# A change to a kernel

A Trainium2 kernel in raw Bass. Each change is traced through the code before it is run; then its result is given, and at the end why.

## The inputs

From the reference program:

~~~python
D_MODEL = 2048
BATCH = 1
SEQ = 256
DEPTH = 2
HEAD_DIM = 128
N_Q_HEADS = 8
N_KV_HEADS = 2
GQA_GROUP = N_Q_HEADS // N_KV_HEADS
N_MEM_HEADS = 4
MEM_TOKENS = 256
SGU_GROUPS = 4
SGU_CHUNK = 128
Q_BLOCK = 128
GRID_W = 64
ROPE_THETA = 10000.0
N_BRANCH = 3
EPS = 1e-6
D_FF = -(-8 * D_MODEL // (3 * 256)) * 256
SGU_WIDTH = SGU_GROUPS * HEAD_DIM
Q_WIDTH = N_Q_HEADS * HEAD_DIM
KV_WIDTH = N_KV_HEADS * HEAD_DIM
MEM_WIDTH = N_MEM_HEADS * HEAD_DIM
GATE_WIDTH = N_BRANCH * D_MODEL
IN_WIDTH = 2 * SGU_WIDTH + Q_WIDTH + 2 * KV_WIDTH + MEM_WIDTH + GATE_WIDTH
SPLIT_IDX = [2 * SGU_WIDTH,
             2 * SGU_WIDTH + Q_WIDTH,
             2 * SGU_WIDTH + Q_WIDTH + KV_WIDTH,
             2 * SGU_WIDTH + Q_WIDTH + 2 * KV_WIDTH,
             2 * SGU_WIDTH + Q_WIDTH + 2 * KV_WIDTH + MEM_WIDTH]
kernel_name = "hybrid_gated_sgu_gqa_memxattn_encoder"
_drawn_inputs = setup_inputs
def setup_inputs(seed: int = 0) -> dict:
    key = jax.random.key(seed)
    ks = jax.random.split(key, 24)
    f32 = jnp.float32
    def nrm(k, shape, fan_in):
        return jax.random.normal(k, shape, f32) * (fan_in ** -0.5)
    def gain(k, shape):
        return 1.0 + 0.05 * jax.random.normal(k, shape, f32)
    L = DEPTH
    return {
        "x": jax.random.normal(ks[0], (BATCH, SEQ, D_MODEL), f32),
        "mem": jax.random.normal(ks[1], (BATCH, MEM_TOKENS, D_MODEL), f32),
        "norm_mix": gain(ks[2], (L, D_MODEL)),
        "w_in": nrm(ks[3], (L, D_MODEL, IN_WIDTH), D_MODEL),
        "gate_b": 0.01 * jax.random.normal(ks[4], (L, N_BRANCH, D_MODEL), f32),
        "sgu_norm": gain(ks[5], (L, HEAD_DIM)),
        "sgu_w": nrm(ks[6], (L, SGU_GROUPS, SGU_CHUNK, SGU_CHUNK), SGU_CHUNK),
        "sgu_b": 1.0 + 0.05 * jax.random.normal(ks[7], (L, SGU_GROUPS, SGU_CHUNK), f32),
        "q_norm": gain(ks[8], (L, HEAD_DIM)),
        "k_norm": gain(ks[9], (L, HEAD_DIM)),
        "mem_norm": gain(ks[10], (L, D_MODEL)),
        "w_mem_kv": nrm(ks[11], (L, D_MODEL, 2 * MEM_WIDTH), D_MODEL),
        "mq_norm": gain(ks[12], (L, HEAD_DIM)),
        "mk_norm": gain(ks[13], (L, HEAD_DIM)),
        "w_br_sgu": nrm(ks[14], (L, SGU_WIDTH, D_MODEL), SGU_WIDTH),
        "w_br_attn": nrm(ks[15], (L, Q_WIDTH, D_MODEL), Q_WIDTH),
        "w_br_mem": nrm(ks[16], (L, MEM_WIDTH, D_MODEL), MEM_WIDTH),
        "w_out": nrm(ks[17], (L, D_MODEL, D_MODEL), D_MODEL),
        "norm_ffn": gain(ks[18], (L, D_MODEL)),
        "w_gate_up": nrm(ks[19], (L, D_MODEL, 2 * D_FF), D_MODEL),
        "w_down": nrm(ks[20], (L, D_FF, D_MODEL), D_FF),
    }
def setup_inputs(seed=0):
    import zlib
    import numpy as np
    out = dict(_drawn_inputs(seed))
    spreads = {}
    factors = {'gate_b': 8.0,
     'q_norm': 8.0,
     'k_norm': 8.0,
     'mem_norm': 8.0,
     'mq_norm': 8.0,
     'mk_norm': 8.0}
    for name, (base, spread) in spreads.items():
        noise = np.random.default_rng([zlib.crc32(name.encode()), seed]).standard_normal(out[name].shape)
        drawn = base * np.exp(spread * noise) if base else spread * noise
        out[name] = __import__('jax').numpy.asarray(drawn.astype(out[name].dtype))
    for name, factor in factors.items():
        out[name] = (out[name] * factor).astype(out[name].dtype)
    return out
~~~

## The kernel

This version passes the check below. Parts that the changes do not touch are left out, as marked.

~~~python
from contextlib import ExitStack
import numpy as np
import concourse.bass as bass
from concourse import mybir
F32 = mybir.dt.float32
F32R = mybir.dt.float32r
I32 = mybir.dt.int32
ALU = mybir.AluOpType
ACT = mybir.ActivationFunctionType
AX_X = mybir.AxisListType.X
P = 128
DEPTH = 2
D = 2048
SEQ = 256
TB = SEQ // P
HD = 128
N_Q, N_KV, N_MEM = 8, 2, 4
GROUP = N_Q // N_KV
N_HEADS = N_MEM + N_Q
SGU_G = 4
D_FF = 5632
N_BRANCH = 3
EPS = 1e-6
GRID_W = 64
ROPE_THETA = 10000.0
SCALE = float(HD) ** -0.5
COLS = 512
KT = D // P
UNIT_KT = 4
HALF_KT = 2
UNIT = UNIT_KT * COLS
HALF = HALF_KT * COLS
NC = D // COLS
FULL = KT // HALF_KT
RAW_SLOTS = 4
DMA_RING = 2048
SPLIT_SLOTS = 4
ACT_GROUPS = D_FF // COLS
PART = 4
LAST = ACT_GROUPS - 2 * PART
SQ = 32
QUADS = P // SQ
MEMROW_UNIT, XT_UNIT, X_UNIT = RAW_SLOTS + 2, RAW_SLOTS + 3, 3 * RAW_SLOTS
TR_Y0 = 6 + NC
PARTS = ((0, PART), (PART, PART), (2 * PART, LAST))
WARM_UP = 5
SEED = float(0x5F3759DF)
def units_of(w, chunk):
    k = w.shape[0] // (UNIT_KT * P)
    return (w[:, chunk * COLS:(chunk + 1) * COLS].reshape(k, UNIT_KT, P, COLS)
            .transpose(0, 2, 1, 3).reshape(k, P, UNIT))
# ... lines 52 to 74 left out
N_UNITS = (2 * KT + 6 * KT + 3 * NC * KT + NC * (4 + 4 + 8) + NC * KT + 2 * ACT_GROUPS * KT
           + NC * D_FF // P) // UNIT_KT
MEM_UNIT = N_UNITS - 3 * NC * PART
FFN_ORDER = [("a", 0)]
# ... lines 79 to 82 left out
FFN_ACC = {name: (2, 0, 1)[i % 3] for i, name in enumerate(FFN_ORDER)}
LAST_ACC = FFN_ACC[len(PARTS) - 1, NC - 1]
V_MEM, V_MIX, V_FFN, V_MQ, V_MK, V_SGUB = 0, KT, 2 * KT, 3 * KT, 3 * KT + 1, 3 * KT + 2
N_VEC = V_SGUB + SGU_G
class Counts:
    def __init__(self):
        self.n = {}
    def add(self, name, k=1):
        self.n[name] = self.n.get(name, 0) + k
    def at(self, name, more=0, times=1):
        return self.n.get(name, 0) * times + more
def trunk(nc, weights, x_in, xT_in, mem_in, memT_in, vecs_in, gains_in, sguT_in, rope_in, bias_in, out):
    with ExitStack() as ctx:
        def sb(name, shape, dt=F32):
            return ctx.enter_context(nc.sbuf_tensor(name, shape, dt))
        def psum(name, shape):
            return ctx.enter_context(nc.psum_tensor(name, shape, F32))
        def sem(name):
            return ctx.enter_context(nc.semaphore(name))
        raw = sb("raw", [P, RAW_SLOTS, UNIT])
        w_hi = sb("w_hi", [P, SPLIT_SLOTS, HALF], F32R)
        w_lo = sb("w_lo", [P, SPLIT_SLOTS, HALF], F32R)
        a_hi = sb("a_hi", [P, KT, SEQ], F32R)
        a_lo = sb("a_lo", [P, KT, SEQ], F32R)
        b_hi = sb("b_hi", [P, KT, SEQ], F32R)
        b_lo = sb("b_lo", [P, KT, SEQ], F32R)
        x = sb("x", [P, TB, D])
        y = sb("y", [P, TB * D])
        rows = sb("rows", [P, 6, TB, COLS])
        mem_v = sb("mem_v", [P, TB, COLS])
        mem_kT = sb("mem_kT", [P, N_MEM, SEQ])
        mem_qT = sb("mem_qT", [P, N_MEM, SEQ])
        kT = sb("kT", [P, N_KV, SEQ])
        qT = sb("qT", [P, N_Q, SEQ])
        prob_b = sb("prob_b", [P, TB, SEQ])
        rope = sb("rope", [P, 2, TB, HD])
        turns = sb("turn", [P, 4, TB, HD])
        vecs_all = sb("vecs_all", [P, DEPTH, N_VEC])
        ident = sb("ident", [P, P])
        bias = sb("bias", [P, 2, COLS])
        stats = sb("stats", [P, 112])
        R_U, R_V, R_KV, R_MQ, R_Q = 0, 1, 2, 3, 4
        R_MK, R_TMP = R_Q, R_Q + 1
        y_rows = y[:, :].rearrange("p (t n) -> p t n", t=TB)
        xT = x[:, :, :].rearrange("p t d -> p (t d)").rearrange("p (k s) -> p k s", k=KT)
        memT = y[:, :].rearrange("p (k s) -> p k s", k=KT)
        mem_rows = rows[:, 0:4, :, :].rearrange("p a t n -> p (a t n)").rearrange("p (t n) -> p t n", t=TB)
        v_rows = rows[:, R_KV, :, N_KV * HD:COLS]
        sguT = qT[:, 0:2, :].rearrange("p a b -> p (a b)")
        gains = qT[:, 2:4, :].rearrange("p a b -> p (a b)")[:, 0:3 * HD]
        rs_mem, rs_x, rs_ffn = stats[:, 0:2], stats[:, 2:4], stats[:, 4:6]
        ss_mem, ss_x, ss_sum = stats[:, 6:8], stats[:, 8:10], stats[:, 10:12]
        ss_ffn = stats[:, 12:20].rearrange("p (t c) -> p t c", t=TB)
        ss, rs, newton, guess = stats[:, 20:28], stats[:, 28:36], stats[:, 36:44], stats[:, 44:52]
        q_scale = stats[:, 52:76].rearrange("p (g t h) -> p g t h", g=3, t=TB)
        top = stats[:, 76:80].rearrange("p (b t) -> p b t", t=TB)
        low = stats[:, 80:84].rearrange("p (b t) -> p b t", t=TB)
        den = stats[:, 84:88].rearrange("p (b t) -> p b t", t=TB)
        inv = stats[:, 88:92].rearrange("p (b t) -> p b t", t=TB)
        roles = [((a_hi, a_lo), (b_hi, b_lo)), ((b_hi, b_lo), (a_hi, a_lo))]
        acc = [psum(f"acc{i}", [P, TB, COLS]) for i in range(3)]
        tr = psum("tr", [P, 4, SEQ])
        scores = acc[2]
        pT_ps = tr[:, 0:2, :]
        oT_ps = tr[:, 2:4, :]
        raw_loaded = [sem(f"raw_loaded{s}") for s in range(RAW_SLOTS)]
        hi_ready, lo_ready, half_used = sem("hi_ready"), sem("lo_ready"), sem("half_used")
        taken = [sem(f"taken{i}") for i in range(3)]
        tr_done, tr_free = sem("tr_done"), sem("tr_free")
        op_hi = sem("op_hi")
        mem_ready, head_ready = sem("mem_ready"), sem("head_ready")
        rows_ready = sem("rows_ready")
        sig_ready = sem("sig_ready")
        sgu_done, sums_done, rs_ready = sem("sgu_done"), sem("sums_done"), sem("rs_ready")
        mem_loaded = [sem(f"mem_loaded{s}") for s in range(FULL)]
        second_loaded = [sem(f"second_loaded{s}") for s in range(RAW_SLOTS)]
        quarter_loaded, first_hi, first_ready = sem("quarter_loaded"), sem("first_hi"), sem("first_ready")
        first_op = sem("first_op")
        tail_ready = sem("tail_ready")
        xT_loaded, h_ready = sem("xT_loaded"), sem("h_ready")
        x_loaded, memrow_loaded = sem("x_loaded"), sem("memrow_loaded")
        vecs_loaded, rope_loaded, layer_loaded = sem("vecs_loaded"), sem("rope_loaded"), sem("layer_loaded")
        bias_loaded, bias_used = [sem("bias_loaded0"), sem("bias_loaded1")], sem("bias_used")
        ident_ready = sem("ident_ready")
        scored, low_ready, exp_done = sem("scored"), sem("low_ready"), sem("exp_done")
        inv_ready, prob_ready = sem("inv_ready"), sem("prob_ready")
        pT_done, pT_ready, oT_done = sem("pT_done"), sem("pT_ready"), sem("oT_done")
        stored, x_final = sem("stored"), sem("x_final")
        load_step = sem("load_step")
        def prob(a):
            return rows[:, R_U, :, 0:SEQ] if a % 2 == 0 else prob_b[:, :, :]
        def probT(a):
            return rows[:, R_MQ, a % 2, :].rearrange("p (k s) -> p k s", k=TB)
        def head_kt(a):
            return SGU_G + a
        def columns(c):
            return slice(c * COLS, (c + 1) * COLS) if isinstance(c, int) else bass.ds(c * COLS, COLS)
        def kts(j):
            return slice(4 * j, 4 * j + 4) if isinstance(j, int) else bass.ds(j * 4, 4)
# ... lines 182 to 185 left out
            def load_memory(s):
                kt = slice(s * HALF_KT, (s + 1) * HALF_KT)
                sp.dma_start(memT[:, kt, :], memT_in[:, kt, :]).then_inc(mem_loaded[s], 16)
            def load_unit(u):
                s = u % RAW_SLOTS
                sp.wait_ge(lo_ready, 2 * (u - RAW_SLOTS) + 2)
                sp.dma_start(raw[:, s, :], stream[u]).then_inc(raw_loaded[s], 16)
# ... lines 193 to 223 left out
        def _(pool):
# ... lines 225 to 230 left out
            def load_bias(k, layer):
                pool.wait_ge(bias_used, n.at("bias", 1))
                pool.sem_inc(load_step, 1)
                pool.dma_start(bias[:, k % 2, :], bias_in[layer, k:k + 1, :].to_broadcast([P, COLS])
                               ).then_inc(bias_loaded[k % 2], 16)
                n.add("bias")
            def scale_head(a):
                pool.wait_ge(inv_ready, n.at("head", 1))
                pool.tensor_tensor(prob(a), prob(a), inv[:, a % 2, :].unsqueeze(2).to_broadcast([P, TB, SEQ]),
                                   ALU.mult).then_inc(prob_ready, 1)
                n.add("head")
            pool.wait_ge(half_used, FULL)
# ... lines 243 to 258 left out
        def _(pe):
            n = Counts()
            def half(acc_i, hi, lo, kt, first, last):
                at = n.at("half")
                slot = at % SPLIT_SLOTS
# ... lines 264 to 283 left out
                n.add("half")
            def chunk(acc_i, hi, lo, halves=FULL, kt=0, first=0, upto=None, need=()):
                if first == 0:
                    pe.wait_ge(taken[acc_i], n.at(f"acc{acc_i}", 1))
                    n.add(f"acc{acc_i}")
                for h in range(first, halves if upto is None else upto):
                    if h in need:
                        pe.wait_ge(tr_free, n.at("tr", 1 - need[h]))
                    half(acc_i, hi, lo, kt + h * HALF_KT, h == 0, h == halves - 1)
            def transposes(src, blocks=4):
                pe.wait_ge(tr_free, n.at("tr", 1))
                for b in range(blocks):
                    for t in range(TB):
                        tp = pe.transpose(tr[:, b, t * P:(t + 1) * P], src(b, t), ident[:, :])
                tp.then_inc(tr_done, 1)
                n.add("tr")
            def rows_at(r):
                return lambda b, t: rows[:, r, t, b * HD:(b + 1) * HD]
            def x_at(c):
                return lambda b, t: x[:, t, c * COLS + b * P:c * COLS + (b + 1) * P]
            def y_at(c):
                return lambda b, t: y_rows[:, t, c * COLS + b * P:c * COLS + (b + 1) * P]
            def wait_rows():
                n.add("rows")
                pe.wait_ge(rows_ready, n.at("rows"))
            def wait_taken(acc_i):
                pe.wait_ge(taken[acc_i], n.at(f"acc{acc_i}", 1))
            def head_scores(a):
                if a >= 2:
                    pe.wait_ge(exp_done, n.at("head", -1))
                for t in range(TB):
                    tok = slice(t * P, (t + 1) * P)
                    if a < N_MEM:
                        q_, k_ = mem_qT[:, a, tok], mem_kT[:, a, :]
                    else:
                        q_, k_ = qT[:, a - N_MEM, tok], kT[:, (a - N_MEM) // GROUP, :]
                    mm = pe.matmul(scores[:, a % 2, t * SEQ:(t + 1) * SEQ], q_, k_, start=True, stop=True)
                mm.then_inc(scored, 1)
                n.add("head")
            def head_turn(a):
                pe.wait_ge(prob_ready, n.at("turned", 1))
                if a == 0:
                    pe.wait_ge(tr_free, n.at("tr", 1))
                else:
                    pe.wait_ge(pT_ready, n.at("turned"))
# ... lines 329 to 351 left out
            for layer in range(DEPTH):
                A, B = roles[layer]
# ... lines 354 to 360 left out
                for h in range(FULL):
                    chunk(1, *B, first=h, upto=h + 1)
                    if layer > 0 and h in (1, 4):
                        wait_taken(LAST_ACC)
                        transposes(x_at(2 + h // 4))
                if layer == 0:
                    for h in range(0, FULL, 2):
                        pe.wait_ge(h_ready, h // 2 + 1)
                        chunk(2, *A, first=h, upto=h + 2)
                else:
                    chunk(2, *A, need={0: 3, 2: 2, 4: 1, 6: 0})
                chunk(1, *A)
                n.add("tr")
                chunk(0, *A, upto=6)
                wait_rows()
                for g in range(SGU_G):
                    mm = pe.matmul(acc[2][:, g // 2, g % 2 * SEQ:(g % 2 + 1) * SEQ],
                                   sguT[:, g * P:(g + 1) * P], rows[:, R_V, :, g * HD:(g + 1) * HD],
                                   start=True, stop=True)
                mm.then_inc(sgu_done, 1)
                chunk(0, *A, first=6)
                chunk(1, *A, upto=1)
                wait_rows()
                transposes(rows_at(R_U))
                chunk(1, *A, first=1)
                chunk(0, *A, upto=2)
                wait_rows()
                transposes(rows_at(R_KV), N_KV)
                chunk(0, *A, first=2, upto=4)
                wait_taken(1)
                transposes(rows_at(R_MQ))
                chunk(0, *A, first=4)
                chunk(1, *A, upto=7)
                wait_rows()
                transposes(rows_at(R_Q))
                chunk(1, *A, first=7)
                for i in range(NC * UNIT_KT):
                    for h in range(i % 4 * 2, i % 4 * 2 + 2):
                        chunk(i // 4 % 2, *A, first=h, upto=h + 1)
                        if i == 3 and h == 6:
                            wait_rows()
                            transposes(rows_at(R_Q + 1))
                    if 0 <= i - 1 < N_HEADS:
                        head_scores(i - 1)
                    if 0 <= i - 3 < N_HEADS:
                        head_turn(i - 3)
                    if 0 <= i - 4 < N_HEADS:
                        head_values(i - 4)
                chunk(0, *A, upto=FULL - 1)
                pe.wait_ge(head_ready, n.at("valued"))
                pe.wait_ge(exp_done, n.at("head"))
                chunk(0, *A, first=FULL - 1)
                for _ in range(NC - 1):
                    chunk(1, *A)
                    chunk(0, *B, halves=2)
# ... lines 416 to 420 left out
                chunk(0, *B, halves=2)
                n.add("tr")
                chunk(1, *B, halves=2, kt=4)
                pe.wait_ge(rows_ready, n.at("rows"))
                transposes(y_at(1))
                chunk(2, *B, halves=4, kt=8, upto=2)
# ... lines 427 to 460 left out
        def _(act):
            n = Counts()
            act.dma_start(vecs_all[:, :, :], vecs_in).then_inc(vecs_loaded, 16)
            for s in range(2):
                kt = slice(s * HALF_KT, (s + 1) * HALF_KT)
                act.dma_start(memT[:, kt, :], memT_in[:, kt, :]).then_inc(mem_loaded[s], 16)
            def split(halves):
                for _ in range(halves):
                    h = n.n.get("half", 0)
                    slot, part = h // 2 % RAW_SLOTS, h % 2
                    if part == 0:
                        act.wait_ge(raw_loaded[slot], 16 * (h // (2 * RAW_SLOTS) + 1))
                    elif h < 2 * RAW_SLOTS:
                        act.wait_ge(second_loaded[slot], 16)
                    if h >= SPLIT_SLOTS:
                        act.wait_ge(half_used, h - SPLIT_SLOTS + 1)
                    act.activation(w_hi[:, h % SPLIT_SLOTS, :], raw[:, slot, part * HALF:(part + 1) * HALF],
                                   ACT.Copy).then_inc(hi_ready, 1)
                    n.add("half")
            def chunk_done(lead):
                act.wait_ge(half_used, n.at("half", -lead))
            def wait_tr():
                n.add("tr")
                act.wait_ge(tr_done, n.at("tr"))
            def op_gain(hi, kt0, gain):
                wait_tr()
                for k in range(kt0, kt0 + 4):
                    last = act.activation(hi[:, k, :], tr[:, k - kt0, :], ACT.Copy,
                                          scale=vecs_all[:, layer, gain + k:gain + k + 1])
                last.then_inc(op_hi, 1)
            def op_first(kt0):
                for k in range(kt0, kt0 + 4):
                    last = act.activation(a_hi[:, k, :], xT[:, k, :], ACT.Copy,
                                          scale=vecs_all[:, 0, V_MIX + k:V_MIX + k + 1])
                last.then_inc(op_hi, 1)
            def op_mem(of, s):
                act.wait_ge(mem_loaded[s], 16 * (of + 1))
                for kt in range(s * HALF_KT, (s + 1) * HALF_KT):
                    last = act.activation(roles[of][1][0][:, kt, :], memT[:, kt, :], ACT.Copy,
                                          scale=vecs_all[:, of, V_MEM + kt:V_MEM + kt + 1])
                last.then_inc(op_hi, 1)
            def op_plain(hi):
                wait_tr()
                act.activation(hi, tr[:, :, :], ACT.Copy).then_inc(op_hi, 1)
            def turn_out(dst, scale=1.0, blocks=4):
                wait_tr()
                act.activation(dst, tr[:, 0:blocks, :], ACT.Copy, scale=scale).then_inc(tr_free, 1)
            def take_out(acc_i, r, func):
                chunk_done(4)
                for t in range(TB):
                    last = act.activation(rows[:, r, t, :], acc[acc_i][:, t, :], func, scale=rs_x[:, t:t + 1])
                last.then_inc(taken[acc_i], 1)
                n.add(f"acc{acc_i}")
            def wait_taken(acc_i):
                n.add(f"acc{acc_i}")
                act.wait_ge(taken[acc_i], n.at(f"acc{acc_i}", 1))
            def head_exp(a):
                act.wait_ge(low_ready, n.at("head", 1))
                if a >= 2:
                    act.wait_ge(pT_done, n.at("head", -1))
                for t in range(TB):
                    last = act.activation(prob(a)[:, t, :], scores[:, a % 2, t * SEQ:(t + 1) * SEQ], ACT.Exp,
                                          bias=low[:, a % 2, t:t + 1],
                                          scale=q_scale[:, a // 4, t, a % 4:a % 4 + 1],
                                          accum_out=den[:, a % 2, t:t + 1])
                last.then_inc(exp_done, 1)
                n.add("head")
            def head_pT(a):
                act.wait_ge(pT_done, n.at("pT", 1))
                if a >= 2:
                    act.wait_ge(oT_done, n.at("pT", -1))
                act.activation(probT(a), pT_ps, ACT.Copy).then_inc(pT_ready, 1)
                n.add("pT")
            def head_out(a):
                act.wait_ge(oT_done, n.at("oT", 1))
                act.activation(m_hi[:, head_kt(a), :], oT_ps[:, a % 2, :], ACT.Copy).then_inc(op_hi, 1)
                n.add("oT")
            def row_sums(src, t, out_):
                return act.activation(mem_rows[:, t, :], src[:, t, :], ACT.Square, accum_out=out_[:, t:t + 1])
            for layer in range(DEPTH):
                (h_hi, h_lo), (m_hi, m_lo) = roles[layer]
                if layer == 0:
                    act.wait_ge(ident_ready, 1)
                    act.activation(stats[:, 110:111], prob_b[:, 0, 0:1], ACT.Copy)
                    act.wait_ge(raw_loaded[0], 16)
                    act.activation(w_hi[:, 0, 0:COLS], raw[:, 0, 0:COLS], ACT.Copy).then_inc(first_hi, 1)
                    act.wait_ge(vecs_loaded, 16)
                    act.wait_ge(mem_loaded[0], 16)
                    for kt in range(HALF_KT):
                        act.activation(b_hi[:, kt, :], memT[:, kt, :], ACT.Copy,
                                       scale=vecs_all[:, 0, V_MEM + kt:V_MEM + kt + 1]).then_inc(op_hi, 1)
                    act.wait_ge(quarter_loaded, 16)
                    act.activation(w_hi[:, 0, COLS:HALF], raw[:, 0, COLS:HALF], ACT.Copy).then_inc(hi_ready, 1)
                    n.add("half")
                    for s in range(1, FULL):
# ... lines 556 to 577 left out
                else:
# ... lines 579 to 590 left out
                    split(3)
                    n.add("acc0")
                    split(1)
                    op_gain(h_hi, 12, V_MIX)
                    split(7)
                    n.add("acc1")
                    split(4)
                act.wait_ge(rs_ready, n.at("layer", 1, 2))
                take_out(2, R_U, ACT.Gelu)
                split(3 if layer == 0 else 4)
                split(2)
                turn_out(mem_kT[:, :, :], vecs_all[:, layer, V_MK:V_MK + 1])
                split(2)
                take_out(1, R_V, ACT.Gelu)
                split(4)
                n.add("acc0")
                split(5)
                op_plain(m_hi[:, 0:SGU_G, :])
                split(3)
                n.add("acc1")
                split(6)
                turn_out(kT[:, :, :], blocks=N_KV)
                split(2)
                turn_out(mem_qT[:, :, :], vecs_all[:, layer, V_MQ:V_MQ + 1])
                split(4)
                take_out(0, R_Q, ACT.Copy)
                split(4)
                for s in range((NC + 1) * FULL):
                    split(1)
                    if s == 2:
                        turn_out(qT[:, 0:4, :])
                    if s == 3:
                        take_out(1, R_Q + 1, ACT.Copy)
                    if s == 10:
                        turn_out(qT[:, 4:8, :])
                    if s % 2 == 0 and 0 <= (s - 8) // 2 < N_HEADS:
                        head_exp((s - 8) // 2)
                    if s % 2 == 1 and 0 <= (s - 11) // 2 < N_HEADS:
                        head_pT((s - 11) // 2)
                    if s % 2 == 1 and 0 <= (s - 13) // 2 < N_HEADS:
                        head_out((s - 13) // 2)
                n.add("acc0", NC // 2)
                n.add("acc1", NC // 2)
                def gates(c):
                    split(5)
                    wait_taken(0)
                    act.activation(rows[:, R_U, :, :], rows[:, R_U, :, :], ACT.Sigmoid)
                    act.activation(y_rows[:, :, columns(c)], y_rows[:, :, columns(c)], ACT.Sigmoid
                                   ).then_inc(sig_ready, 1)
                    split(7)
                    wait_taken(1)
                    act.activation(rows[:, R_V, :, :], rows[:, R_V, :, :], ACT.Sigmoid).then_inc(sig_ready, 1)
                    n.add("acc0")
                    n.add("acc1")
                    n.add("acc2")
                for c in range(NC - 1):
# ... lines 647 to 670 left out
                def sigmoid_inner(j):
                    split(4)
                    chunk_done(4)
                    for t in range(TB):
                        last = act.activation(rows[:, R_U, t, :], acc[FFN_ACC["a", j]][:, t, :], ACT.Sigmoid,
                                              scale=rs_ffn[:, t:t + 1])
                    last.then_inc(sig_ready, 1)
                    split(4)
# ... lines 679 to 700 left out
        def _(dve):
# ... lines 702 to 705 left out
            def split(halves):
                for _ in range(halves):
                    h = n.n.get("half", 0)
                    slot, part = h // 2 % RAW_SLOTS, h % 2
                    dve.wait_ge(hi_ready, n.at("half", 1))
                    dve.tensor_tensor(w_lo[:, h % SPLIT_SLOTS, :], raw[:, slot, part * HALF:(part + 1) * HALF],
                                      w_hi[:, h % SPLIT_SLOTS, :].bitcast(F32), ALU.subtract).then_inc(lo_ready, 1)
                    n.add("half")
            def chunk_done(lead=4):
                dve.wait_ge(half_used, n.at("half", -lead))
            def wait_hi():
                n.add("op")
                dve.wait_ge(op_hi, n.at("op"))
            def op_gain(hi, lo, kt0, gain):
                wait_hi()
                for k in range(kt0, kt0 + 4):
                    last = dve.scalar_tensor_tensor(out=lo[:, k, :], in0=tr[:, k - kt0, :],
                                                    scalar=vecs_all[:, layer, gain + k:gain + k + 1],
                                                    in1=hi[:, k, :].bitcast(F32), op0=ALU.mult, op1=ALU.subtract)
                last.then_inc(tr_free, 1)
            def op_first(kt0):
                wait_hi()
                for k in range(kt0, kt0 + 4):
                    last = dve.scalar_tensor_tensor(out=a_lo[:, k, :], in0=xT[:, k, :],
                                                    scalar=vecs_all[:, 0, V_MIX + k:V_MIX + k + 1],
                                                    in1=a_hi[:, k, :].bitcast(F32), op0=ALU.mult, op1=ALU.subtract)
                last.then_inc(h_ready, 1)
            def op_mem(of, s):
                wait_hi()
                hi, lo = roles[of][1]
                for kt in range(s * HALF_KT, (s + 1) * HALF_KT):
                    last = dve.scalar_tensor_tensor(out=lo[:, kt, :], in0=memT[:, kt, :],
                                                    scalar=vecs_all[:, of, V_MEM + kt:V_MEM + kt + 1],
                                                    in1=hi[:, kt, :].bitcast(F32), op0=ALU.mult, op1=ALU.subtract)
                last.then_inc(mem_ready, 1)
            def rows_of(r):
                return rows[:, r, :, :]
            def x_of(c):
                return x[:, :, columns(c)]
            def turn(of, part):
                if part == 0:
                    dve.drain()
                    dve.wait_ge(tr_free, n.at("tr", 1))
                    n.add("tr")
                for pq in range(QUADS):
                    src = of[pq * SQ:(pq + 1) * SQ, :, :].rearrange("p t (k f i) -> p t k f i", f=QUADS, i=SQ)
                    dst = tr[part * SQ:(part + 1) * SQ, :, :].rearrange("p k (t q i) -> p t k q i", t=TB, q=QUADS)
                    last = dve.transpose(dst[:, :, :, pq, :], src[:, :, :, part, :])
                if part == QUADS - 1:
                    last.then_inc(tr_done, 1)
            def op_plain(kt):
                wait_hi()
                dve.tensor_tensor(m_lo[:, kt, :], tr[:, :, :], m_hi[:, kt, :].bitcast(F32), ALU.subtract
                                  ).then_inc(tr_free, 1)
            def rsqrt(out_, sums, width, times=None):
                m = out_.shape[-1]
                v, g, b = newton[:, 0:m], out_, guess[:, 0:m]
                dve.tensor_scalar(v, sums, 1.0 / width, EPS, ALU.mult, ALU.add)
                dve.drain()
                dve.tensor_scalar(b.bitcast(I32), v.bitcast(I32), 1, None, ALU.logical_shift_right)
                dve.drain()
                dve.tensor_scalar(g.bitcast(I32), b.bitcast(I32), -1.0, SEED, ALU.mult, ALU.add)
                for _ in range(3):
                    dve.drain()
                    dve.scalar_tensor_tensor(out=b, in0=g, scalar=-0.5, in1=g, op0=ALU.mult, op1=ALU.mult)
                    dve.drain()
                    dve.tensor_tensor(b, b, v, ALU.mult)
                    dve.drain()
                    last = dve.scalar_tensor_tensor(out=g, in0=b, scalar=1.5, in1=g, op0=ALU.add, op1=ALU.mult)
                if times is not None:
                    dve.drain()
                    last = dve.tensor_scalar(g, g, times, None, ALU.mult)
                return last
            def by_head(r, heads=4):
                return rows[:, r, :, 0:heads * HD].rearrange("p t (h d) -> p t h d", h=heads)
            def head_sums(r, tmp, heads=4):
                dve.tensor_tensor(by_head(tmp, heads), by_head(r, heads), by_head(r, heads), ALU.mult)
                dve.drain()
                dve.tensor_reduce(ss[:, 0:TB * heads].rearrange("p (t h) -> p t h", h=heads), by_head(tmp, heads),
                                  AX_X, ALU.add)
                dve.drain()
            def head_norm(r, heads=4):
                by = rs[:, 0:TB * heads].rearrange("p (t h) -> p t h", h=heads).unsqueeze(3)
                return dve.tensor_tensor(by_head(r, heads), by_head(r, heads),
                                         by.to_broadcast([P, TB, heads, HD]), ALU.mult)
            def rotate(r, tmp, tmp2, which, heads, blocks=range(TB)):
                for t in blocks:
                    src = rows[:, r, t, 0:heads * HD]
                    dst = rows[:, tmp2, t, 0:heads * HD].rearrange("p (h a f i) -> p h a f i", h=heads, a=2, f=2)
                    parts = src.rearrange("p (h a f i) -> p h a f i", h=heads, a=2, f=2)
                    dve.tensor_tensor(rows[:, tmp, t, 0:heads * HD].rearrange("p (h d) -> p h d", h=heads),
                                      src.rearrange("p (h d) -> p h d", h=heads),
                                      turns[:, which, t, :].unsqueeze(1).to_broadcast([P, heads, HD]), ALU.mult)
                    sin = turns[:, which + 1, t, :].rearrange("p (a f i) -> p a f i", a=2, f=2)
                    for f in range(2):
                        dve.tensor_tensor(dst[:, :, :, f, :], parts[:, :, :, 1 - f, :],
                                          sin[:, :, f, :].unsqueeze(1).to_broadcast([P, heads, 2, HD // 4]),
                                          ALU.mult)
                dve.drain()
                for t in blocks:
                    last = dve.tensor_tensor(rows[:, r, t, 0:heads * HD], rows[:, tmp, t, 0:heads * HD],
                                             rows[:, tmp2, t, 0:heads * HD], ALU.add)
                return last
            def take_scaled(acc_i, dst, factor):
                chunk_done()
                for t in range(TB):
                    last = dve.tensor_scalar(dst[:, t, :], acc[acc_i][:, t, :], factor[:, t:t + 1], None, ALU.mult)
                last.then_inc(taken[acc_i], 1)
                n.add(f"acc{acc_i}")
            def take_gate(acc_i, dst, k, lead=4):
                chunk_done(lead)
                dve.wait_ge(bias_loaded[k % 2], n.at(f"bias{k % 2}", 16, 16))
                for t in range(TB):
                    last = dve.scalar_tensor_tensor(out=dst[:, t, :], in0=acc[acc_i][:, t, :],
                                                    scalar=rs_x[:, t:t + 1], in1=bias[:, k % 2, :],
                                                    op0=ALU.mult, op1=ALU.add)
                last.then_inc(taken[acc_i], 1)
                dve.drain().then_inc(bias_used, 1)
                n.add(f"acc{acc_i}")
                n.add(f"bias{k % 2}")
            def take_x(acc_i, c):
                xc = x[:, :, columns(c)]
                last = dve.tensor_tensor(xc, acc[acc_i][:, :, :], xc, ALU.add)
                n.add(f"acc{acc_i}")
                return last
            def wait_taken(acc_i):
                n.add(f"acc{acc_i}")
                dve.wait_ge(taken[acc_i], n.at(f"acc{acc_i}", 1))
            def head_max(a):
                dve.wait_ge(scored, n.at("head", 2))
                dve.tensor_reduce(top[:, a % 2, :], scores[:, a % 2, :].rearrange("p (t k) -> p t k", t=TB),
                                  AX_X, ALU.max)
                dve.drain()
                dve.scalar_tensor_tensor(out=low[:, a % 2, :], in0=top[:, a % 2, :], scalar=-1.0,
                                         in1=q_scale[:, a // 4, :, a % 4], op0=ALU.mult, op1=ALU.mult
                                         ).then_inc(low_ready, 1)
                n.add("head")
            def head_inv(a):
                dve.wait_ge(exp_done, n.at("inv", 1))
                dve.reciprocal(inv[:, a % 2, :], den[:, a % 2, :]).then_inc(inv_ready, 1)
                n.add("inv")
            def head_out(a):
                wait_hi()
                dve.tensor_tensor(m_lo[:, head_kt(a), :], oT_ps[:, a % 2, :], m_hi[:, head_kt(a), :].bitcast(F32),
                                  ALU.subtract).then_inc(head_ready, 1)
# ... lines 851 to 863 left out
            for layer in range(DEPTH):
                (h_hi, h_lo), (m_hi, m_lo) = roles[layer]
                if layer == 0:
# ... lines 867 to 884 left out
                    n.add("sums")
                    dve.wait_ge(sums_done, n.at("sums"))
                    rsqrt(rs_mem, ss_mem, D)
                    split(1)
# ... lines 889 to 903 left out
                else:
# ... lines 905 to 927 left out
                    split(1)
                    n.add("sums")
                    dve.wait_ge(sums_done, n.at("sums"))
                    rsqrt(rs_x, ss_x, D).then_inc(rs_ready, 1)
                    split(1)
                    take_scaled(1, mem_v[:, :, :], rs_mem)
                    split(1)
                    head_sums(R_MK, R_TMP)
                    split(3)
                split(1)
                rsqrt(rs[:, 0:8], ss[:, 0:8], HD)
                dve.drain()
                split(1)
                head_norm(R_MK)
                split(1)
                if layer == 0:
                    n.add("sums")
                    dve.wait_ge(sums_done, n.at("sums"))
                    rsqrt(rs_x, ss_x, D).then_inc(rs_ready, 1)
                turn(rows_of(R_MK), 0)
                split(1)
                turn(rows_of(R_MK), 1)
                split(1)
                turn(rows_of(R_MK), 2)
                split(1)
                turn(rows_of(R_MK), 3)
                split(2)
                wait_taken(2)
                split(1)
                turn_tables()
                split(4)
                wait_taken(1)
                head_sums(R_V, R_TMP)
                split(1)
                rsqrt(rs[:, 0:8], ss[:, 0:8], HD)
                dve.drain()
                split(1)
                for t in range(TB):
                    for g in range(SGU_G):
                        v_ = rows[:, R_V, t, g * HD:(g + 1) * HD]
                        last = dve.scalar_tensor_tensor(out=v_, in0=v_, scalar=rs[:, 4 * t + g:4 * t + g + 1],
                                                        in1=gains[:, 0:HD], op0=ALU.mult, op1=ALU.mult)
                last.then_inc(rows_ready, 1)
                split(1)
                split(2)
                dve.wait_ge(sgu_done, n.at("layer", 1))
                for g in range(SGU_G):
                    u_ = rows[:, R_U, :, g * HD:(g + 1) * HD]
                    sp_ = acc[2][:, g // 2, g % 2 * SEQ:(g % 2 + 1) * SEQ].rearrange("p (t d) -> p t d", t=TB)
                    last = dve.scalar_tensor_tensor(out=u_, in0=sp_, scalar=vecs_all[:, layer, V_SGUB + g:V_SGUB + g + 1],
                                                    in1=u_, op0=ALU.add, op1=ALU.mult)
                last.then_inc(rows_ready, 1)
                n.add("tr", 5)
                split(2)
                take_scaled(0, rows[:, R_KV, :, :], rs_x)
                dve.drain()
                split(1)
                op_plain(slice(0, SGU_G))
                head_sums(R_KV, R_V, N_KV)
                split(1)
                rsqrt(rs[:, 0:TB * N_KV], ss[:, 0:TB * N_KV], HD)
                dve.drain()
                head_norm(R_KV, N_KV)
                dve.drain()
                split(1)
                rotate(R_KV, R_V, R_Q, 2, N_KV).then_inc(rows_ready, 1)
                split(1)
                split(4)
                take_scaled(1, rows[:, R_MQ, :, :], rs_x)
                dve.drain()
                split(1)
                head_sums(R_MQ, R_V)
                split(1)
                rsqrt(q_scale[:, 0, :, :].rearrange("p t h -> p (t h)"), ss[:, 0:8], HD, SCALE)
                split(2)
                split(5)
                wait_taken(0)
                head_sums(R_Q, R_V)
                split(1)
                rsqrt(q_scale[:, 1, :, :].rearrange("p t h -> p (t h)"), ss[:, 0:8], HD, SCALE)
                split(1)
                rotate(R_Q, R_V, R_TMP, 0, 4).then_inc(rows_ready, 1)
                split(1)
                for s in range((NC + 1) * FULL):
                    split(1)
                    if s == 4:
                        wait_taken(1)
                        head_sums(R_Q + 1, R_V)
                    if s == 5:
                        rsqrt(q_scale[:, 2, :, :].rearrange("p t h -> p (t h)"), ss[:, 0:8], HD, SCALE)
                    if s == 6:
                        rotate(R_Q + 1, R_V, R_Q, 0, 4).then_inc(rows_ready, 1)
                    if s >= FULL + 3 and s % FULL == 3:
                        c = s // FULL - 1
                        take_gate(c % 2, y_rows[:, :, columns(c)], c)
                    if s % 2 == 1 and 0 <= (s - 7) // 2 < N_HEADS:
                        head_max((s - 7) // 2)
                    if s % 2 == 1 and 0 <= (s - 9) // 2 < N_HEADS:
                        head_inv((s - 9) // 2)
                    if s % 2 == 1 and 0 <= (s - 13) // 2 < N_HEADS:
                        head_out((s - 13) // 2)
                def wait_sig():
                    n.add("sig")
                    dve.wait_ge(sig_ready, n.at("sig"))
                def gates(c):
                    yc = y_rows[:, :, columns(c)]
                    split(4)
                    take_gate(0, rows[:, R_U, :, :], 4)
                    for k in range(7):
                        split(1)
                        if c == NC - 1 and k < QUADS:
                            turn(y_rows[:, :, columns(0)], k)
                    take_gate(1, rows[:, R_V, :, :], 5, lead=3)
                    split(3)
                    wait_sig()
                    dve.tensor_tensor(yc, yc, acc[0][:, :, :], ALU.mult).then_inc(taken[0], 1)
                    n.add("acc0")
                def branch(acc_i, r, c):
                    yc = y_rows[:, :, columns(c)]
                    dve.tensor_tensor(rows[:, r, :, :], rows[:, r, :, :], acc[acc_i][:, :, :], ALU.mult
                                      ).then_inc(taken[acc_i], 1)
                    n.add(f"acc{acc_i}")
                    dve.drain()
                    return dve.tensor_tensor(yc, yc, rows[:, r, :, :], ALU.add)
                for c in range(NC - 1):
# ... lines 1053 to 1057 left out
                    chunk_done()
                    branch(2, R_U, c).then_inc(rows_ready, 1)
                    split(4)
                c = NC - 1
# ... lines 1062 to 1071 left out
                chunk_done()
                branch(2, R_U, c).then_inc(rows_ready, 1)
                split(3)
                op_plain(slice(12, 16))
# ... lines 1076 to 1093 left out
                split(1)
                dve.wait_ge(sums_done, n.at("sums"))
                dve.tensor_reduce(ss_sum, ss_ffn, AX_X, ALU.add)
                dve.drain()
                rsqrt(rs_ffn, ss_sum, D).then_inc(rs_ready, 1)
                split(1)
                def take_inner(acc_i, r):
                    for t in range(TB):
                        last = dve.scalar_tensor_tensor(out=rows[:, r, t, :], in0=acc[acc_i][:, t, :],
                                                        scalar=rs_ffn[:, t:t + 1], in1=rows[:, R_U, t, :],
                                                        op0=ALU.mult, op1=ALU.mult)
                    last.then_inc(taken[acc_i], 1)
                    n.add(f"acc{acc_i}")
                def gate_inner(j):
                    split(5)
                    wait_sig()
                    take_inner(FFN_ACC["a", j], R_U)
                    split(3)
                def add_x(p, c, before, after):
                    split(before)
                    chunk_done()
                    i = FFN_ACC[p, c]
                    take_x(i, c).then_inc(taken[i], 1)
                    if layer == DEPTH - 1 and p == len(PARTS) - 1:
                        dve.drain().then_inc(x_final, 1)
                    split(after)
                for p, (j0, groups) in enumerate(PARTS):
# ... lines 1121 to 1159 left out
    both = np.stack([cos, sin]).astype(np.float32).reshape(2, TB, P, HD)
    return np.ascontiguousarray(both.transpose(2, 0, 1, 3))
def kernel(x, mem, norm_mix, w_in, gate_b, sgu_norm, sgu_w, sgu_b, q_norm, k_norm, mem_norm, w_mem_kv,
# ... lines 1163 to 1165 left out
    def per_feature(v):
        return np.asarray(v).reshape(-1, P).T
# ... lines 1168 to 1170 left out
        at = 0
# ... lines 1172 to 1196 left out
    args = [nc.dram_tensor(name, a.shape, F32, kind="ExternalInput").ap() for name, a in arrays.items()]
    out = nc.dram_tensor("out", tuple(np.shape(x)), F32, kind="ExternalOutput").ap()
# ... lines 1199 to 1202 left out
~~~

## The check

Each version is built for the chip and then run in the instruction-level simulator with its race detector on. The run must end, and the outputs must be finite and agree with the reference within bounds. A version can fail by a data race, a semaphore race, a deadlock, NaN or inf, wrong values, a read of memory that it has not written, or a refusal by the build. The simulator fills memory that was never written with NaN and refuses most reads of bytes that still belong to an earlier tile.

## Change 1, to the kernel above

~~~diff
--- before.py
+++ after.py
@@ -120,7 +120,8 @@
         vecs_all = sb("vecs_all", [P, DEPTH, N_VEC])
         ident = sb("ident", [P, P])
         bias = sb("bias", [P, 2, COLS])
-        stats = sb("stats", [P, 112])
+        stats = sb("stats", [P, 192])
+        junk = sb("junk", [P, HD])
         R_U, R_V, R_KV, R_MQ, R_Q = 0, 1, 2, 3, 4
         R_MK, R_TMP = R_Q, R_Q + 1
         y_rows = y[:, :].rearrange("p (t n) -> p t n", t=TB)
@@ -133,7 +134,8 @@
         rs_mem, rs_x, rs_ffn = stats[:, 0:2], stats[:, 2:4], stats[:, 4:6]
         ss_mem, ss_x, ss_sum = stats[:, 6:8], stats[:, 8:10], stats[:, 10:12]
         ss_ffn = stats[:, 12:20].rearrange("p (t c) -> p t c", t=TB)
-        ss, rs, newton, guess = stats[:, 20:28], stats[:, 28:36], stats[:, 36:44], stats[:, 44:52]
+        ss, rs, newton, guess = stats[:, 20:28], stats[:, 28:36], stats[:, 140:164], stats[:, 164:188]
+        kv_ss, q_ss = stats[:, 112:116], stats[:, 116:140]
         q_scale = stats[:, 52:76].rearrange("p (g t h) -> p g t h", g=3, t=TB)
         top = stats[:, 76:80].rearrange("p (b t) -> p b t", t=TB)
         low = stats[:, 80:84].rearrange("p (b t) -> p b t", t=TB)
@@ -150,6 +152,7 @@
         taken = [sem(f"taken{i}") for i in range(3)]
         tr_done, tr_free = sem("tr_done"), sem("tr_free")
         op_hi = sem("op_hi")
+        heads_turned = sem("heads_turned")
         mem_ready, head_ready = sem("mem_ready"), sem("head_ready")
         rows_ready = sem("rows_ready")
         sig_ready = sem("sig_ready")
@@ -379,17 +382,9 @@
                                    start=True, stop=True)
                 mm.then_inc(sgu_done, 1)
                 chunk(0, *A, first=6)
-                chunk(1, *A, upto=1)
-                wait_rows()
-                transposes(rows_at(R_U))
-                chunk(1, *A, first=1)
-                chunk(0, *A, upto=2)
-                wait_rows()
-                transposes(rows_at(R_KV), N_KV)
-                chunk(0, *A, first=2, upto=4)
-                wait_taken(1)
-                transposes(rows_at(R_MQ))
-                chunk(0, *A, first=4)
+                chunk(1, *A)
+                n.add("tr")
+                chunk(0, *A)
                 chunk(1, *A, upto=7)
                 wait_rows()
                 transposes(rows_at(R_Q))
@@ -400,6 +395,9 @@
                         if i == 3 and h == 6:
                             wait_rows()
                             transposes(rows_at(R_Q + 1))
+                    if i == 1:
+                        pe.wait_ge(heads_turned, n.at("layer", 2, 2))
+                        n.add("layer")
                     if 0 <= i - 1 < N_HEADS:
                         head_scores(i - 1)
                     if 0 <= i - 3 < N_HEADS:
@@ -505,8 +503,14 @@
             def turn_out(dst, scale=1.0, blocks=4):
                 wait_tr()
                 act.activation(dst, tr[:, 0:blocks, :], ACT.Copy, scale=scale).then_inc(tr_free, 1)
-            def take_out(acc_i, r, func):
+            def take_out(acc_i, r, func, sums=None):
                 chunk_done(4)
+                if sums is not None:
+                    heads = sums.shape[1] // TB
+                    for t in range(TB):
+                        for g in range(heads):
+                            act.activation(junk[:, :], acc[acc_i][:, t, g * HD:(g + 1) * HD], ACT.Square,
+                                           scale=rs_x[:, t:t + 1], accum_out=sums[:, t * heads + g:t * heads + g + 1])
                 for t in range(TB):
                     last = act.activation(rows[:, r, t, :], acc[acc_i][:, t, :], func, scale=rs_x[:, t:t + 1])
                 last.then_inc(taken[acc_i], 1)
@@ -603,24 +607,20 @@
                 split(2)
                 take_out(1, R_V, ACT.Gelu)
                 split(4)
-                n.add("acc0")
+                take_out(0, R_KV, ACT.Copy, kv_ss)
+                split(3)
+                op_plain(m_hi[:, 0:SGU_G, :])
                 split(5)
-                op_plain(m_hi[:, 0:SGU_G, :])
-                split(3)
-                n.add("acc1")
-                split(6)
-                turn_out(kT[:, :, :], blocks=N_KV)
-                split(2)
-                turn_out(mem_qT[:, :, :], vecs_all[:, layer, V_MQ:V_MQ + 1])
-                split(4)
-                take_out(0, R_Q, ACT.Copy)
+                take_out(1, R_MQ, ACT.Copy, q_ss[:, 0:8])
+                split(8)
+                take_out(0, R_Q, ACT.Copy, q_ss[:, 8:16])
                 split(4)
                 for s in range((NC + 1) * FULL):
                     split(1)
                     if s == 2:
                         turn_out(qT[:, 0:4, :])
                     if s == 3:
-                        take_out(1, R_Q + 1, ACT.Copy)
+                        take_out(1, R_Q + 1, ACT.Copy, q_ss[:, 16:24])
                     if s == 10:
                         turn_out(qT[:, 4:8, :])
                     if s % 2 == 0 and 0 <= (s - 8) // 2 < N_HEADS:
@@ -742,6 +742,12 @@
                 return rows[:, r, :, :]
             def x_of(c):
                 return x[:, :, columns(c)]
+            def turn_heads(dst, of, part):
+                for pq in range(QUADS):
+                    src = of[pq * SQ:(pq + 1) * SQ, :, :].rearrange("p t (k f i) -> p t k f i", f=QUADS, i=SQ)
+                    to = dst[part * SQ:(part + 1) * SQ, :, :].rearrange("p k (t q i) -> p t k q i", t=TB, q=QUADS)
+                    last = dve.transpose(to[:, :, :, pq, :], src[:, :, :, part, :])
+                return last
             def turn(of, part):
                 if part == 0:
                     dve.drain()
@@ -944,6 +950,8 @@
                     n.add("sums")
                     dve.wait_ge(sums_done, n.at("sums"))
                     rsqrt(rs_x, ss_x, D).then_inc(rs_ready, 1)
+                dve.tensor_tensor(vecs_all[:, layer, V_MK:V_MK + 1], vecs_all[:, layer, V_MK:V_MK + 1],
+                                  vecs_all[:, layer, V_MQ:V_MQ + 1], ALU.mult)
                 turn(rows_of(R_MK), 0)
                 split(1)
                 turn(rows_of(R_MK), 1)
@@ -976,45 +984,47 @@
                     sp_ = acc[2][:, g // 2, g % 2 * SEQ:(g % 2 + 1) * SEQ].rearrange("p (t d) -> p t d", t=TB)
                     last = dve.scalar_tensor_tensor(out=u_, in0=sp_, scalar=vecs_all[:, layer, V_SGUB + g:V_SGUB + g + 1],
                                                     in1=u_, op0=ALU.add, op1=ALU.mult)
-                last.then_inc(rows_ready, 1)
-                n.add("tr", 5)
-                split(2)
-                take_scaled(0, rows[:, R_KV, :, :], rs_x)
-                dve.drain()
-                split(1)
-                op_plain(slice(0, SGU_G))
-                head_sums(R_KV, R_V, N_KV)
-                split(1)
-                rsqrt(rs[:, 0:TB * N_KV], ss[:, 0:TB * N_KV], HD)
+                turn(rows_of(R_U), 0)
+                split(1)
+                turn(rows_of(R_U), 1)
+                split(1)
+                turn(rows_of(R_U), 2)
+                split(1)
+                wait_taken(0)
+                rsqrt(rs[:, 0:TB * N_KV], kv_ss, HD)
                 dve.drain()
                 head_norm(R_KV, N_KV)
+                split(1)
+                turn(rows_of(R_U), 3)
+                split(1)
+                rotate(R_KV, R_V, R_Q, 2, N_KV)
+                split(1)
+                op_plain(slice(0, SGU_G))
+                split(1)
                 dve.drain()
-                split(1)
-                rotate(R_KV, R_V, R_Q, 2, N_KV).then_inc(rows_ready, 1)
-                split(1)
+                for part in range(QUADS):
+                    last = turn_heads(kT, rows[:, R_KV, :, 0:N_KV * HD], part)
+                    if part % 2 == 1:
+                        split(1)
+                last.then_inc(heads_turned, 1)
+                split(2)
+                wait_taken(1)
+                for part in range(QUADS):
+                    split(1)
+                    last = turn_heads(mem_qT, rows_of(R_MQ), part)
+                last.then_inc(heads_turned, 1)
+                n.add("tr", 2)
                 split(4)
-                take_scaled(1, rows[:, R_MQ, :, :], rs_x)
-                dve.drain()
-                split(1)
-                head_sums(R_MQ, R_V)
-                split(1)
-                rsqrt(q_scale[:, 0, :, :].rearrange("p t h -> p (t h)"), ss[:, 0:8], HD, SCALE)
+                wait_taken(0)
+                split(1)
+                rotate(R_Q, R_V, R_TMP, 0, 4).then_inc(rows_ready, 1)
                 split(2)
-                split(5)
-                wait_taken(0)
-                head_sums(R_Q, R_V)
-                split(1)
-                rsqrt(q_scale[:, 1, :, :].rearrange("p t h -> p (t h)"), ss[:, 0:8], HD, SCALE)
-                split(1)
-                rotate(R_Q, R_V, R_TMP, 0, 4).then_inc(rows_ready, 1)
-                split(1)
                 for s in range((NC + 1) * FULL):
                     split(1)
                     if s == 4:
                         wait_taken(1)
-                        head_sums(R_Q + 1, R_V)
                     if s == 5:
-                        rsqrt(q_scale[:, 2, :, :].rearrange("p t h -> p (t h)"), ss[:, 0:8], HD, SCALE)
+                        rsqrt(q_scale.rearrange("p g t h -> p (g t h)"), q_ss, HD, SCALE)
                     if s == 6:
                         rotate(R_Q + 1, R_V, R_Q, 0, 4).then_inc(rows_ready, 1)
                     if s >= FULL + 3 and s % FULL == 3:
~~~

### Trace

1. Hunks in order.
   - `stats` grows to 192 columns and `junk` [P, HD] is new: about 0.8 KiB per partition.
   - `newton`/`guess` move to 140:164 and 164:188; `kv_ss` is 112:116, `q_ss` 116:140.
   - New semaphore `heads_turned`.
   - PE drops the transposes of `R_U`, `R_KV`, `R_MQ`, with two `wait_rows` and one `wait_taken(1)`.
   - PE waits on `heads_turned` at `i == 1`.
   - `take_out` gains squares with `accum_out` into `sums`.
   - ACT takes `acc0` (KV), `acc1` (MQ) and `acc0` (Q) itself; its `split` calls are re-cut.
   - DVE gains `turn_heads`, multiplies `V_MK` by `V_MQ`, turns `R_U` into `tr`, and turns KV and MQ heads into `kT` and `mem_qT`.
   - All 24 `q_scale` columns come from one `rsqrt` at `s == 5`.

2. Are the new `stats` views disjoint? `ss` 20:28, `rs` 28:36, `q_scale` 52:76, `inv` up to 92, the warm-up cell 110, then 112:116, 116:140, 140:164, 164:188. None overlaps, and `rsqrt` with m = 24 fits `newton[:, 0:24]`. `q_ss` is written at `t * heads + g` inside each group of 8, which matches `"p g t h -> p (g t h)"`. Closed.

3. `tr` bookkeeping. After the `R_MK` turn, PE adds one for `R_U` by `n.add("tr")` and two by `transposes(rows_at(R_Q))` and `transposes(rows_at(R_Q + 1))`: 3. DVE: `turn(rows_of(R_U), 0)` adds 1 and `n.add("tr", 2)` gives 3. ACT waits in `op_plain` and two `turn_out`: 3. `tr_free` gets one from DVE's `op_plain` and two from `turn_out`: 3. Consistent.

4. `rows_ready`. DVE drops two increments (after the SGU product and after the KV rotate), and PE drops the two matching `wait_rows`. The MQ transposes had a `wait_taken(1)` instead. Consistent. `heads_turned` gets 2 per layer; PE's `n.at("layer", 2, 2)` asks for 2 and then 4 if no left-out PE line adds to "layer".

5. `V_MK` product. DVE writes it, then `turn(..., 0)` begins with `dve.drain()`, and ACT reads `V_MK` only after `tr_done` from the fourth part. The `V_MQ` gain moves from query to key on the same feature partition, so the scores keep their value. Closed.

6. DVE `split` total between the SGU product and the 40-trip loop. Old: 2+1+1+1+1+4+1+1+2+5+1+1+1 = 22. New: seven single splits (after turn 0, 1, 2, `head_norm`, turn 3, rotate, `op_plain`), 2 in the KV loop, 2, 4 in the MQ loop, 4, 1, 2 = 22. Equal.

7. ACT `split` total from `take_out(1, R_V, ACT.Gelu)` to the same loop. Old: 4, 5, 3, 6, 2, 4, then `take_out(0, R_Q, ...)`, then 4 = 28. New: 4, KV take, 3, 5, MQ take, 8, Q take, 4 = 24. Is there a hidden split that makes up four? The new `take_out` contains none, and the hunk is complete from the R_V take to the loop head. ACT is four halves short per layer, while DVE and PE are unchanged (PE's removed code replaced split chunks by whole `chunk(1, *A)` and `chunk(0, *A)`).

8. Could the old numbers hold slack that makes the new takes correct? Let N be ACT's half count at the R_V take.
   - Old ACT reaches the loop at N+28. Old DVE reaches it 20 splits after `take_scaled(0, rows[:, R_KV, :, :], rs_x)`, whose count is M. Both count the same halves, so M = N+8.
   - DVE's `chunk_done()` there waits for `half_used >= M-4 = N+4`.
   - Is that exactly the end of the KV chunk? The gate take at s = 11 waits for M+20+12-4 = M+28, which is 32 halves, four chunks (MQ, Q, Q+1, gate 0), past M-4. At ACT, R_V waits for N-4, Q for N+20 and Q+1 for N+28: V end, V end + 24, V end + 32. PE's order V, KV, MQ, Q, Q+1 in chunks of 8 agrees.
   - A common slack k for all takes remains conceivable from spacing alone. A chunk holds 8 halves and PE is the only incrementer of chunk progress shown, so k of 4 would mean every old take waited half a chunk into the next. `FULL` is 8, and `take_gate(1, ..., lead=3)` and `chunk_done(4)` are written as leads over the end of a chunk. The lead of 4 equals `SPLIT_SLOTS`: ACT can be at most four halves ahead of PE. So the old waits name the chunk ends.

9. New waits by hand. The KV chunk covers halves N-4 to N+3, ending at N+4.
   - KV take: ACT count N+4, `act.wait_ge(half_used, n.at("half", -lead))` asks for N. Only four of the eight KV halves are done.
   - MQ take: count N+12, waits for N+8; the MQ chunk ends at N+12.
   - Q take: count N+20, waits for N+16; the chunk ends at N+20.
   - Q+1 at s = 3: count N+28, waits for N+24; the chunk ends at N+28.

   Each take is half a chunk early.

10. Does anything else order ACT's KV reads of `acc[0]` after PE's last four halves? ACT has already split halves up to N+3, so `hi_ready` lets PE run them without any later ACT step, and DVE supplies `w_lo` for them independently. PE's `wait_rows` before the SGU matmuls depends on DVE, not on ACT's take. In the other direction ACT waits on nothing but `half_used >= N`. So ACT's square and copy of `acc[0][:, t, ...]` and PE's matmuls of halves N to N+3 into both banks of `acc[0]` are unordered. The Trainium skill's PSUM page says that a TensorE write and a ScalarE read of the same bank and quadrant at once collide, unarbitrated. This is a data race on every schedule.

11. Later consequence. The missing four ACT halves per layer leave `hi_ready` behind what DVE's `split` awaits, so the run would also starve. Partial sums would give wrong values too. Both come after the race in layer 0.

12. Remaining places. `turn_heads` stays in SBUF and writes `kT` after a `dve.drain()`. `rotate(R_KV, R_V, R_Q, 2, N_KV)` uses `R_Q` as scratch at about DVE count N+11. ACT writes `R_Q` after `half_used >= N+16`, which needs later DVE halves, so that order holds. `junk` is written and read by nobody else; repeated ACT writes stay on one FIFO queue.

13. Weighing. The first fault met is ACT's early read of `acc[0]` in `take_out(0, R_KV, ACT.Copy, kv_ss)`, certain in layer 0. Starvation and wrong values rank behind it. The forecast is a data race on PSUM.

Verdict before the run: it fails with a data race (chance of passing: 3 in 100).

### Result

The version failed with a data race.

~~~text
PsumBankConflict: PSUM bank conflict (core 0): Activation READ(acc0) and the earlier PE WRITE(acc0) both use PSUM bank 0, partitions 0-31, and nothing orders them: the earlier instruction is PE instruction #440 and engine Activation is only synchronized with PE instructions through #437.
Prior Instruction I-1696 :  PE Matmult out=[dt.float32@acc0_set:[[1024, 128], [1, 512]]] in=[dt.float32r@w_hi_set:[[4096, 128], [1, 512]], dt.float32r@a_lo_set+2048:[[4096, 128], [1, 128]]] start_tensor_calc=False stop_tensor_calc=False tile_size=(128, 128) tile_position=(0, 0) 
Current Instruction I-14716 : ACT Activation wait:S[half_used]>=36 out=[dt.float32@junk_set:[[128, 128], [1, 128]], dt.float32@stats_set+112:[[192, 128], [1, 1]]] in=[dt.float32@acc0_set:[[1024, 128], [1, 128]], 0, dt.float32@stats_set+2:[[192, 128], [1, 1]], 0] func=ActivationFunctionType.Square 
~~~

## Trying a fix

Steps 7 and 9 found it: `half_used>=36` is N with N = 36, and Activation, synced through PE #437, reads `acc0` beside PE #440. ACT needs four more halves before the KV take. Also, `head_norm(R_KV, N_KV)` lost its `dve.drain()` before `rotate`; it returns too.

~~~diff
--- before.py
+++ after.py
@@ -607,5 +607,5 @@
                 split(2)
                 take_out(1, R_V, ACT.Gelu)
-                split(4)
+                split(8)
                 take_out(0, R_KV, ACT.Copy, kv_ss)
                 split(3)
@@ -995,4 +995,5 @@
                 dve.drain()
                 head_norm(R_KV, N_KV)
+                dve.drain()
                 split(1)
                 turn(rows_of(R_U), 3)
~~~

The KV, MQ, Q and Q+1 takes now stand at N+8, N+16, N+24 and N+32 and wait for N+4, N+12, N+20 and N+28, the four chunk ends. ACT's total is again 28, like DVE's. DVE turns the last part of `R_U` at N+10 while ACT waits at N+11, so no cycle shows. The drain orders the normalised keys before `rotate`. Risks are a left-out PE use of "layer" and the hand-over of `R_KV` and `R_MQ` to ACT. Chance of passing: 80 in 100.

The patched version failed with a data race.

~~~text
RaceCondition: Single-core race (core 0)
WRITE(junk) without proper synchronization with prior op WRITE(junk) which is Activation instruction #91, but this WRITE is only synchronized with Activation instructions through #86.
Prior Instruction I-14726 : ACT Activation wait:S[half_used]>=40 out=[dt.float32@junk_set:[[128, 128], [1, 128]], dt.float32@stats_set+112:[[192, 128], [1, 1]]] in=[dt.float32@acc0_set:[[1024, 128], [1, 128]], 0, dt.float32@stats_set+2:[[192, 128], [1, 1]], 0] func=ActivationFunctionType.Square 
Current Instruction I-14727 : ACT Activation out=[dt.float32@junk_set:[[128, 128], [1, 128]], dt.float32@stats_set+113:[[192, 128], [1, 1]]] in=[dt.float32@acc0_set+128:[[1024, 128], [1, 128]], 0, dt.float32@stats_set+2:[[192, 128], [1, 1]], 0] func=ActivationFunctionType.Square 
~~~

### A second try, on top of the first

The first fault is gone: the KV take now waits for `half_used>=40`, its chunk end. A fault that it hid shows. The take's first square, #91, writes all of `junk`, its sum going to `stats` column 112. The next square, with its sum in column 113, writes the same `junk` again, and ACT is synchronised with itself only through #86. The change's single 128-column `junk` causes this, and step 12's queue-order argument was wrong. The KV take has four squares and the MQ, Q and Q+1 takes eight each, so a repair by separate outputs must give up to eight of them. A larger `junk` would cost 4 KiB. `rows[:, R_V]` has exactly 2 x 512 = 8 x 128 columns and holds nothing live at these takes, so no wait or drain is needed between squares.

~~~diff
--- before.py
+++ after.py
@@ -122,5 +122,4 @@
         bias = sb("bias", [P, 2, COLS])
         stats = sb("stats", [P, 192])
-        junk = sb("junk", [P, HD])
         R_U, R_V, R_KV, R_MQ, R_Q = 0, 1, 2, 3, 4
         R_MK, R_TMP = R_Q, R_Q + 1
@@ -510,5 +509,6 @@
                     for t in range(TB):
                         for g in range(heads):
-                            act.activation(junk[:, :], acc[acc_i][:, t, g * HD:(g + 1) * HD], ACT.Square,
+                            act.activation(rows[:, R_V, t, g * HD:(g + 1) * HD],
+                                           acc[acc_i][:, t, g * HD:(g + 1) * HD], ACT.Square,
                                            scale=rs_x[:, t:t + 1], accum_out=sums[:, t * heads + g:t * heads + g + 1])
                 for t in range(TB):
~~~

Each square of a take now has its own columns. Successive takes are ordered through `hi_ready`, PE and `half_used`. At the KV take `half_used>=N+4` puts the SGU reads of `R_V` behind; at MQ and Q+1, N+12 and N+28 put the `rotate` calls at DVE counts N+11 and N+26 behind. Each `rotate` follows a `wait_taken`. The risk is another hidden race, or a left-out PE use of "layer"; removing `junk` takes no space. Chance of passing: 80 in 100.

The patched version passed the check.

The pass confirms the counts and outputs set apart; the patched version was not run on a chip, where queue order and an unread `junk` make the second fault harmless. The added halves cure the early takes. The separate `junk` goes, and `R_V` becomes scratch for both ACT and DVE. No run tested the returned `dve.drain()` alone, so its need is not proven. That left-out lines leave `R_V` alone at these takes is likely, not shown.

## Why change 1 failed

`chunk_done(4)` names a chunk's end only when the engine that calls it has counted four halves past that end. Before the change DVE took KV at its own count N+8, so the same lead was right. The takes moved to ACT, and ACT's splits before the KV take were not recounted. Since all the takes share one counter, four halves before the KV take mend the MQ, Q and Q+1 takes as well. On a chip the early read does harm: partial sums, and a PSUM collision that the Trainium skill's PSUM page says is not arbitrated but ends with error 1004.

The second rule is the checker's: two writes of the same bytes by ACT need an order that it can see, and the place in ACT's queue is not one. Between takes that order comes through `hi_ready`, PE and `half_used`; within one take nothing supplied it. The earlier code never met this, because its `take_out` wrote each token block to its own columns of `rows`. On a chip ScalarE's queue is strict FIFO and nothing reads the squares, only their sums, so this second fault harms nothing there.

The trace in hindsight. Steps 7 and 9 decided the first failure and hold: 24 ACT halves against 28, and a KV wait for N instead of N+4. The first message, with that wait and a PE write of `acc0` that nothing orders, closed the doubt that step 8 raised, a common slack in all the takes. Step 12 is wrong for this check on one point: one FIFO queue did not order the repeated ACT writes of `junk`, and the second run failed on them. Step 11's starvation on `hi_ready` and wrong values were not run; the patched version has neither, as its ACT count is whole again. The trace passed over the `dve.drain()` that no longer stood between `head_norm(R_KV, N_KV)` and the rotation that reads `R_KV`. The first patch restores it and the second keeps it, and no run shows whether the checker objects without it. Step 4 made its `heads_turned` count depend on left-out PE lines and said so.

To carry over. When evacuations move to another engine whose waits derive from its own running count of work units, recount that engine's splits up to each take, and compare the resulting wait with the producer's chunk end and the per-layer total with the other engines. Where the check does not count queue order, give back-to-back instructions separate outputs, even for results that nobody reads, or put between them an order that it does count.
